# A change to a kernel

A Trainium2 kernel in Tile. Each change is traced through the code before it is run; then its result is given, and at the end why.

## The inputs

From the reference program:

~~~python
D_MODEL = 1024
BATCH = 1
SEQ = 512
DEPTH = 1
SSD_EXPAND = 2
SSD_D_INNER = SSD_EXPAND * D_MODEL
SSD_HEAD_DIM = 64
SSD_HEADS = SSD_D_INNER // SSD_HEAD_DIM
SSD_GROUPS = 4
SSD_HEADS_PER_GROUP = SSD_HEADS // SSD_GROUPS
SSD_STATE = 128
SSD_CONV = 4
SSD_CHUNK = 128
SSD_CONV_CH = SSD_D_INNER + 2 * SSD_GROUPS * SSD_STATE
SSD_DT_MIN = 0.001
SSD_DT_MAX = 0.1
DA_HEAD_DIM = 64
DA_HEADS = D_MODEL // (2 * DA_HEAD_DIM)
DA_V_DIM = 2 * DA_HEAD_DIM
DA_WIDTH = DA_HEADS * 2 * DA_HEAD_DIM
Q_BLOCK = 128
N_BRANCH = 2
D_FF = 2816
EPS = 1e-6
IN_SIZES = [SSD_D_INNER, SSD_CONV_CH, SSD_HEADS, DA_WIDTH, DA_WIDTH, DA_WIDTH, N_BRANCH * D_MODEL]
D_IN_PROJ = sum(IN_SIZES)
IN_SPLITS = np.cumsum(IN_SIZES)[:-1].tolist()
GDN_HEADS = 8
GDN_DK = 128
GDN_DV = 128
GDN_CONV = 4
GDN_CHUNK = 64
DSA_HEADS = 8
DSA_KV_HEADS = 2
DSA_DH = 128
IDX_HEADS = 8
IDX_DIM = 64
TOPK_MAX = 256
FFN_CONV = 3
GDN_QK_W = GDN_HEADS * GDN_DK
GDN_V_W = GDN_HEADS * GDN_DV
def setup_inputs(seed=0):
    out = dict(first_inputs(seed))
    for name, value in second_inputs(seed + 1).items():
        if name != "x":
            out[name + "_2"] = value
    return out
def setup_inputs(seed=0):
    import zlib
    import numpy as np
    out = dict(_drawn_inputs(seed))
    spreads = {}
    factors = {'gate_b': 7.844,
     'ssd_conv_b': 3.274,
     'ffn2_post_g': 2.987,
     'norm1_g_2': 5.691,
     'gdn_norm_g_2': 8.0,
     'idx_k_norm_g_2': 8.0,
     'branch_gate_b_2': 8.0,
     'norm2_g_2': 15.345,
     'ffn_conv_b_2': 29.912,
     'final_g_2': 23.83}
    for name, (base, spread) in spreads.items():
        noise = np.random.default_rng([zlib.crc32(name.encode()), seed]).standard_normal(out[name].shape)
        drawn = base * np.exp(spread * noise) if base else spread * noise
        out[name] = __import__('jax').numpy.asarray(drawn.astype(out[name].dtype))
    for name, factor in factors.items():
        out[name] = (out[name] * factor).astype(out[name].dtype)
    return out
~~~

## The kernel

This version passes the check below. Parts that the changes do not touch are left out, as marked.

~~~python
import math
from collections import deque
from contextlib import ExitStack
import numpy as np
import concourse.bass as bass
import concourse.tile as tile
from concourse import mybir
from concourse._compat import with_exitstack
from concourse.masks import make_identity
F32 = mybir.dt.float32
FR = mybir.dt.float32r
BF = mybir.dt.bfloat16
AF = mybir.ActivationFunctionType
OP = mybir.AluOpType
P = 128
# ... lines 16 to 41 left out
BIG = 1e30
# ... lines 43 to 79 left out
class Kern:
# ... lines 81 to 83 left out
    def __init__(self, ctx, tc, ap, out, stop=None):
        self.tc, self.nc, self.ap, self.out, self.stop = tc, tc.nc, ap, out, stop
        self.cp = ctx.enter_context(tc.tile_pool(name="const", bufs=1))
# ... lines 87 to 106 left out
    def m(self, name="m", dt=F32, shape=(P, T)):
        return self.mp.tile(list(shape), dt, name=self.nm(name), tag="m")
# ... lines 109 to 294 left out
    def rows1(self, acc, n, half, cs=ALL):
# ... lines 296 to 302 left out
        nc.scalar.activation(sd[:, i0:i1], p[:, i0:i1], AF.Sqrt,
                             bias=self.eps4[:, 0:1] if half else self.eps1[:, 0:1], scale=s / n)
# ... lines 305 to 307 left out
    def rows2(self, r, cs=ALL):
        rb = self.pss()
        for i in range(cs.start // P, cs.stop // P):
            self.nc.tensor.transpose(rb[:, i * P:(i + 1) * P], r[:, i:i + 1].to_broadcast([P, P]), self.ident)
# ... lines 312 to 318 left out
    def make_x(self, k, gname, x, cs=ALL):
# ... lines 320 to 324 left out
        nc.scalar.activation(xh, h, AF.Copy, scale=self.vec(gname, k))
# ... lines 326 to 427 left out
    def conv_silu(self, ps, name, nch, f, bias):
# ... lines 429 to 432 left out
        w = [self.vec(name, j * nch + f) for j in range(4)]
        if bias is not None:
            nc.scalar.activation(a, x, AF.Identity, scale=w[3], bias=bias)
        else:
            nc.scalar.activation(a, x, AF.Copy, scale=w[3])
        yield
        for j in (2, 1, 0):
            s = 3 - j
            nc.vector.scalar_tensor_tensor(a[:, s:], x[:, :T - s], w[j], a[:, s:], op0=OP.mult, op1=OP.add)
        yield
        nc.scalar.activation(x, a, AF.Tanh)
        yield
        nc.vector.scalar_tensor_tensor(a, x, 1.0, a, op0=OP.add, op1=OP.mult)
        return a
    def split_to(self, src, g):
        nc = self.nc
        hi = self.m("sh", FR)
        nc.scalar.activation(hi, src, AF.Copy, scale=g)
        lo = self.m("sl", FR)
        nc.vector.scalar_tensor_tensor(lo, src, g, hi.bitcast(F32), op0=OP.mult, op1=OP.subtract)
        return hi, lo
    def stack_split(self, x, eng):
        nc = self.nc
        u, v = self.m("su", FR), self.m("sv", FR)
        lo, hi = slice(0, 64), slice(64, P)
        nc.scalar.activation(u[lo], x[lo], AF.Copy)
        nc.scalar.activation(v[hi], x[hi], AF.Copy)
        yield
        eng.tensor_tensor(u[hi], x[lo], u[lo].bitcast(F32), op=OP.subtract)
        eng.tensor_tensor(v[lo], x[hi], v[hi].bitcast(F32), op=OP.subtract)
        return u, v
    def stack_dup(self, x, eng):
        nc = self.nc
        u, v, r = self.m("du", FR), self.m("dv", FR), self.m("dr", FR)
        lo, hi = slice(0, 64), slice(64, P)
        nc.scalar.activation(u[lo], x[lo], AF.Copy)
        nc.scalar.activation(v[hi], x[hi], AF.Copy)
        yield
        nc.scalar.activation(u[hi], x[lo], AF.Copy)
        nc.scalar.activation(v[lo], x[hi], AF.Copy)
        eng.tensor_tensor(r[lo], x[lo], u[lo].bitcast(F32), op=OP.subtract)
        eng.tensor_tensor(r[hi], x[hi], v[hi].bitcast(F32), op=OP.subtract)
        return u, v, r
    def stack_mm(self, ps, q, k, m, qs, w):
        r = slice(64 * m, 64 * m + 64)
        self.nc.tensor.matmul(ps[:, :w], q[m][:, qs], k[m][:, :w], start=True, stop=False)
        self.nc.tensor.matmul(ps[:, :w], q[m][r, qs], k[2][r, :w], start=False, stop=True)
    def softplus(self, v, w, out, mid):
        nc = self.nc
        a, e, s, d = (mid(w) for _ in range(4))
        nc.scalar.activation(a, v, AF.Abs)
        nc.scalar.activation(e, a, AF.Exp, scale=-1.0)
        nc.vector.tensor_scalar(s, e, 1.0, None, op0=OP.add)
        nc.scalar.activation(a, s, AF.Ln)
        nc.vector.scalar_tensor_tensor(d, s, -1.0, e, op0=OP.add, op1=OP.subtract)
        nc.vector.reciprocal(s, s)
        nc.vector.tensor_tensor(d, d, s, op=OP.mult)
        nc.vector.tensor_tensor(a, a, d, op=OP.subtract)
        nc.vector.scalar_tensor_tensor(out, v, 0.0, a, op0=OP.max, op1=OP.add)
    def keep(self, w, name, dt=F32):
        return self.sp.tile([P, w], dt, name=self.nm(name), tag=name, bufs=1)
    def mids(self):
        cur = {}
        def mid(w, dt=F32):
            t, n = cur.get(dt, (None, 4))
            if n == 4:
                t, n = self.m("mid", dt), 0
            cur[dt] = t, n + 1
            return t[:, n * P:n * P + w]
        return mid
    def row(self, name):
        o, n = ROFF[name]
        return self.pr[:, o:o + n]
    def ssd_consts(self):
        nc, cp = self.nc, self.cp
        t = self.m("ssdc")
        self.tri, self.allones = t[:, 0:P], t[:, P:2 * P]
        nc.gpsimd.memset(self.tri, 1.0)
        nc.gpsimd.affine_select(self.tri, self.tri, pattern=[[1, P]], compare_op=OP.is_ge, fill=0.0, base=0,
                                channel_multiplier=-1)
# ... lines 513 to 523 stand in the diff
            z = self.m("zl")[0:24].rearrange("p (h s) -> p h s", h=4)
            nc.gpsimd.memset(z, 1.0)
            w = self.m("zw")[0:24].rearrange("p (h s) -> p h s", h=4)
            nc.gpsimd.affine_select(w, z, pattern=[[-1, 4], [0, P]], compare_op=OP.is_equal, fill=0.0, base=-4 * half,
                                    channel_multiplier=1)
            nc.gpsimd.affine_select(z, z, pattern=[[-1, 4], [0, P]], compare_op=OP.is_equal, fill=0.0,
                                    base=-8 - 4 * half, channel_multiplier=1)
            nc.vector.tensor_tensor(self.segL[half], w, z, op=OP.add)
        z = self.m("zl")[0:24].rearrange("p (c l) -> p c l", c=4)
        w = self.m("zw")[0:24].rearrange("p (c l) -> p c l", c=4)
        nc.gpsimd.memset(z, -1.0)
        nc.gpsimd.affine_select(w, z, pattern=[[-1, 4], [0, P]], compare_op=OP.is_equal, fill=0.0, base=-16,
                                channel_multiplier=1)
        nc.gpsimd.affine_select(z, z, pattern=[[-1, 4], [0, P]], compare_op=OP.is_equal, fill=0.0, base=-20,
                                channel_multiplier=1)
        nc.vector.tensor_tensor(self.segR.rearrange("p (c l) -> p c l", c=4), w, z, op=OP.add)
        self.nega = cp.tile([P, 32], F32, name="nega")
        nc.scalar.activation(self.nega, self.row("ssd_A_log"), AF.Exp)
        nc.vector.tensor_scalar(self.nega, self.nega, -1.0, None, op0=OP.mult)
        t = self.m("ssdt").rearrange("p (i h c) -> p i h c", i=4, c=4)
        self.ssd_dt_tile, self.ssd_ea, self.ssd_dec, self.ssd_cd = (t[:, i] for i in range(4))
    def ssd_dt(self, u):
        nc = self.nc
        mid = self.mids()
        yield 2
        p = self.pss()
        self.transposes(p, [u[:, c * P:(c + 1) * P] for c in range(4)])
        v = mid(P)
        v3 = v.rearrange("p (h c) -> p h c", c=4)
        nc.vector.tensor_tensor(v3, p.rearrange("p (c x) -> p x c", c=4)[:, 0:32, :],
                                self.row("ssd_dt_bias").unsqueeze(2).to_broadcast([P, 32, 4]), op=OP.add)
        dt = self.ssd_dt_tile
        self.softplus(v, P, dt.rearrange("p h c -> p (h c)"), mid)
        a = mid(P)
        nc.vector.tensor_tensor(a.rearrange("p (h c) -> p h c", c=4), dt,
                                self.nega.unsqueeze(2).to_broadcast([P, 32, 4]), op=OP.mult)
        yield 5
        p = self.pss()
        nc.tensor.matmul(p[:, 0:P], self.tri, a, start=True, stop=True)
        nc.tensor.matmul(p[:, P:2 * P], self.allones, a, start=True, stop=True)
        ac = mid(P)
        nc.vector.tensor_copy(ac, p[:, 0:P])
        d = mid(P)
        nc.vector.tensor_tensor(d, p[:, P:2 * P], ac, op=OP.subtract)
        nc.scalar.activation(self.ssd_dec.rearrange("p h c -> p (h c)"), d, AF.Exp)
        nc.scalar.activation(self.ssd_cd.rearrange("p h c -> p (h c)"), p[:, P:2 * P], AF.Exp)
        nc.scalar.activation(self.ssd_ea.rearrange("p h c -> p (h c)"), ac, AF.Exp)
        yield 2
        p = self.pss()
        nc.tensor.transpose(p[:, 0:P], ac, self.ident)
        hi, lo = mid(P, FR), mid(P, FR)
        nc.scalar.activation(hi, p[:, 0:P], AF.Copy)
        nc.vector.tensor_tensor(lo, p[:, 0:P], hi.bitcast(F32), op=OP.subtract)
        nc.sync.dma_start(self.dseg[0], hi.bitcast(F32))
        nc.sync.dma_start(self.dseg[1], lo.bitcast(F32))
    def ssd_rows(self, g):
        nc = self.nc
        for i in range(2):
            nc.sync.dma_start(self.segR.bitcast(F32)[8 * i:8 * i + 8, :].rearrange("h (c l) -> h c l", c=4),
                              self.dseg[i].rearrange("(h c) l -> h c l", c=4)[8 * g:8 * g + 8])
            for j in range(2):
                nc.sync.dma_start(self.segL[j].bitcast(F32)[16 + 4 * i:20 + 4 * i],
                                  self.dseg[i].rearrange("(h c) l -> c h l", c=4)[:, 8 * g + 4 * j:8 * g + 4 * j + 4, :])
    def ssd_group(self, g, st):
        nc = self.nc
        hs = slice(8 * g, 8 * g + 8)
        def bc(t, c):
            return t[:, hs, c].unsqueeze(2).to_broadcast([P, 8, 64])
        def v8(t):
            return t.rearrange("p (h d) -> p h d", h=8)
        ch = [slice(c * P, (c + 1) * P) for c in range(4)]
        yield from self.after("dt", ("g", g - 1))
        while not ("B" in st and "C" in st and all(x is not None for x in st["x"])):
            yield WAIT
        BT, CT, xf = st["B"], st["C"], st["x"]
        self.ssd_rows(g)
        pb = self.pss()
        self.transposes(pb, [BT[:, s] for s in ch])
        bt = self.m("bt")
        nc.scalar.activation(bt, pb, AF.Copy)
        pc = self.pss()
        for s in ch:
# ... lines 606 to 611 stand in the diff
            px = self.pss()
            self.transposes(px, [xf[j][:, ch[c]] for j in range(4)])
            x, d = self.m("X"), self.m("Dx")
            nc.vector.tensor_tensor(v8(x), v8(px), bc(self.ssd_dt_tile, c), op=OP.mult)
            nc.vector.tensor_tensor(v8(d), v8(px), self.row("ssd_D")[:, hs].unsqueeze(2).to_broadcast([P, 8, 64]),
                                    op=OP.mult)
            X.append(x)
            Dx.append(d)
            if c < 3:
                t = self.m("xd")
                nc.gpsimd.tensor_tensor(v8(t), v8(x), bc(self.ssd_dec, c), op=OP.mult)
                xd.append(t)
            yield
# ... lines 625 to 636 stand in the diff
                ps = self.pss()
                nc.tensor.matmul(ps, bt[:, ch[c]], xd[c], start=True, stop=True)
                S.append(self.m("S"))
                if c == 0:
                    nc.vector.tensor_copy(S[0], ps)
                else:
                    nc.vector.tensor_tensor(S[c], Sd, ps, op=OP.add)
                if c < 2:
                    Sd = self.m("Sd")
                    nc.gpsimd.tensor_tensor(v8(Sd), v8(S[c]), bc(self.ssd_cd, c + 1), op=OP.mult)
            yield
        yield 2
        ss = self.sp.tile([P, 4], F32, name=self.nm("ss"), tag="ssdss", bufs=2)
        y = []
        for c in range(4):
            yd = self.pss()
            for h in range(8):
                nc.tensor.matmul(yd[:, h * 64:(h + 1) * 64], M[h][:, ch[c]], X[c][:, h * 64:(h + 1) * 64],
                                 start=True, stop=True)
            t = self.m("y")
            if c == 0:
                nc.vector.tensor_tensor(t, yd, Dx[c], op=OP.add)
            else:
                yo = self.pss()
                nc.tensor.matmul(yo, CT[:, ch[c]], S[c - 1], start=True, stop=True)
                nc.vector.tensor_tensor(Dx[c], Dx[c], yd, op=OP.add)
                nc.vector.tensor_tensor(v8(t), v8(yo), bc(self.ssd_ea, c), op=OP.mult)
                nc.vector.tensor_tensor(t, t, Dx[c], op=OP.add)
            y.append(t)
            yield
        for c in range(4):
            while len(st["z"]) < 4:
                yield WAIT
            nc.vector.scalar_tensor_tensor(y[c], y[c], self.rhalf[:, c:c + 1], st["z"][c], op0=OP.mult, op1=OP.mult)
            sq = self.m("sq")
            nc.scalar.activation(sq, y[c], AF.Square, accum_out=ss[:, c:c + 1])
            if c % 2:
                yield
        r = self.rpow(ss, 512)
        yield 4
        for c in range(4):
            nc.vector.tensor_scalar(y[c], y[c], r[:, c:c + 1], None, op0=OP.mult)
        yield 2
        st["yT"] = []
        for j in range(4):
            pt = self.pss()
            self.transposes(pt, [y[c][:, ch[j]] for c in range(4)])
            st["yT"].append(self.split_to(pt, self.vec("ssd_norm_g", 4 * g + j)))
            yield
    def rpow(self, ss, n):
        w = ss.shape[1]
        v, r = self.small(w), self.small(w)
        self.nc.vector.tensor_scalar(v, ss, 1.0 / n, EPS, op0=OP.mult, op1=OP.add)
        self.nc.gpsimd.tensor_tensor(r, v, self.mhalf.to_broadcast([P, w]), op=OP.pow)
        return r
    def att_consts(self):
        nc, cp = self.nc, self.cp
        self.dist = self.m("dist")
        nc.gpsimd.iota(self.dist, pattern=[[-1, T]], base=384, channel_multiplier=1,
                       allow_small_or_imprecise_dtypes=True)
        self.pmask = self.m("pmask")
        nc.gpsimd.memset(self.pmask, 0.0)
        nc.gpsimd.affine_select(self.pmask, self.pmask, pattern=[[-1, T]], compare_op=OP.is_ge, fill=BIG, base=384,
                                channel_multiplier=1)
        t = self.m("t")
        dots = self.small(2)
        for i in range(2):
            nc.vector.tensor_tensor(t[:, 0:64], self.row(f"da_lambda_q{i + 1}"), self.row(f"da_lambda_k{i + 1}"),
                                    op=OP.mult)
            nc.vector.tensor_reduce(dots[:, i:i + 1], t[:, 0:64], axis=mybir.AxisListType.X, op=OP.add)
        nc.scalar.activation(dots, dots, AF.Exp)
        self.neglam = cp.tile([P, 1], F32, name="neglam")
        lam_init = 0.8 - 0.6 * math.exp(-0.3 * 0)
        nc.vector.tensor_tensor(self.neglam, dots[:, 1:2], dots[:, 0:1], op=OP.subtract)
        nc.vector.tensor_scalar(self.neglam, self.neglam, -lam_init, None, op0=OP.add)
        self.subg = cp.tile([P, 1], F32, name="subg")
        nc.vector.tensor_scalar(self.subg, self.vec("da_subln_g", 0), 1.0 - lam_init, None, op0=OP.mult)
    def att_head(self, h, st):
        nc = self.nc
        yield
# ... lines 717 to 731 left out
        def scores(i):
# ... lines 733 to 735 left out
            for m in range(2):
# ... lines 737 to 739 left out
                nc.vector.tensor_tensor_reduce(e[:, :w], ps[:, :w], nb[:, off:], scale=0.125, scalar=3e38,
                                               op0=OP.add, op1=OP.min, accum_out=mn[:, m:m + 1])
                nc.scalar.activation(e[:, :w], e[:, :w], AF.Exp, scale=-1.0, bias=mn[:, m:m + 1],
# ... lines 743 to 790 left out
        nc.vector.tensor_tensor(o.rearrange("p (i e) -> p i e", i=4), po.rearrange("p (i e) -> p i e", i=4),
                                r.unsqueeze(2).to_broadcast([P, 4, P]), op=OP.mult)
# ... lines 793 to 796 left out
    def mixer1_seq(self):
# ... lines 798 to 818 left out
        def ev_z(g):
            def ev(i, ps):
                t = self.m("zt")
                nc.scalar.activation(t, ps, AF.Tanh, scale=self.rhalf[:, i:i + 1])
# ... lines 823 to 847 left out
        def ev_gate(b, f, gt):
            def ev(ps):
                t = self.m("gt")
                nc.vector.tensor_tensor(t, ps, self.rb, op=OP.mult)
                nc.scalar.activation(t, t, AF.Tanh, scale=0.5, bias=self.vec("gate_b", 8 * b + f))
# ... lines 853 to 857 left out
        def ev_att(f, gt):
            def ev(ps):
# ... lines 860 to 865 left out
                nc.scalar.activation(hi, t, AF.Copy, scale=0.5)
# ... lines 867 to 905 left out
    def mix2_consts(self):
# ... lines 907 to 920 left out
        self.segmb = self.keep(64, "segm", BF)
        nc.vector.tensor_copy(self.segmb, c[1][:, P:P + 64])
        self.gL = [self.m("gL", FR)[0:12].rearrange("p (h s) -> p h s", h=4) for _ in range(2)]
        for i in range(2):
            nc.vector.tensor_copy(self.gL[i], c[1][0:12, 192:320].unsqueeze(1).to_broadcast([12, 4, P]))
# ... lines 926 to 932 left out
        nc.vector.tensor_copy(z[:, 0:256].rearrange("p (c i) -> p c i", c=4),
                              c[1][0:12, 320:324].unsqueeze(2).to_broadcast([12, 4, 64]))
# ... lines 935 to 937 left out
        nc.scalar.activation(self.nega2, self.row("gdn_a_log_2"), AF.Exp)
        nc.vector.tensor_scalar(self.nega2, self.nega2, -1.0, None, op0=OP.mult)
    def misc_rows(self, u):
# ... lines 941 to 956 left out
        nc.vector.tensor_tensor(hc(v), th[:, 64:72, :],
                                self.row("gdn_dt_bias_2").unsqueeze(2).to_broadcast([P, 8, 4]), op=OP.add)
        g = mid(32)
        self.softplus(v, 32, g, mid)
        nc.vector.tensor_tensor(hc(g), hc(g), self.nega2.unsqueeze(2).to_broadcast([P, 8, 4]), op=OP.mult)
        beta = self.beta = keep("beta")
        nc.scalar.activation(hc(beta), th[:, 72:80, :], AF.Tanh, scale=0.5)
# ... lines 964 to 974 left out
        nc.scalar.activation(self.gdec, d, AF.Exp)
        nc.scalar.activation(self.geG, G[:, 0:32], AF.Exp)
        nc.scalar.activation(self.gdl, p[:, 64:128], AF.Exp)
# ... lines 978 to 996 left out
        nc.vector.tensor_tensor(x4[:, :, 0:64], ikv, mean.unsqueeze(2).to_broadcast([P, 4, 64]), op=OP.add)
# ... lines 998 to 1002 left out
        nc.vector.tensor_tensor(x4[:, :, 0:64], x4[:, :, 0:64], r.unsqueeze(2).to_broadcast([P, 4, 64]), op=OP.mult)
        nc.vector.tensor_tensor(x4[:, :, 0:64], x4[:, :, 0:64],
                                self.row("idx_k_norm_g_2").unsqueeze(1).to_broadcast([P, 4, 64]), op=OP.mult)
# ... lines 1006 to 1024 left out
    def gdn_pre(self, h, st, pair):
# ... lines 1026 to 1029 left out
        def bc(t):
            return t[:, 4 * h:4 * h + 4].unsqueeze(2).to_broadcast([P, 4, P])
# ... lines 1032 to 1045 left out
        nc.gpsimd.tensor_tensor(r, v, self.mhalf.to_broadcast([P, 8]), op=OP.pow)
# ... lines 1047 to 1049 left out
        nc.tensor.matmul(pe[:, 0:256].rearrange("p (c i) -> p c i", c=4), self.identb,
                         self.segmb.unsqueeze(1).to_broadcast([P, 4, 64]), start=False, stop=True)
        GB = v4(self.m("GB"))
        pe8 = pe.rearrange("p (c i) -> p c i", c=8)
        nc.scalar.activation(GB[:, :, 64:128], pe8[:, 0:4, :], AF.Exp)
        nc.vector.tensor_tensor(GB[:, :, 0:64], GB[:, :, 64:128], pe8[:, 4:8, :], op=OP.mult)
        nc.gpsimd.tensor_tensor(GB[:, :, 0:64], GB[:, :, 0:64], self.strict.unsqueeze(1).to_broadcast([P, 4, 64]),
# ... lines 1057 to 1063 left out
        for c in range(4):
            nc.scalar.activation(kn[:, ch[c]], tk[:, ch[c]], AF.Copy, scale=r[:, 4 + c:5 + c])
        nc.vector.tensor_tensor(v4(qn), v4(tq), r[:, 0:4].unsqueeze(2).to_broadcast([P, 4, P]), op=OP.mult)
# ... lines 1067 to 1093 left out
    def gdn_solve(self, A):
# ... lines 1095 to 1113 left out
        for j in range(30, -1, -1):
# ... lines 1115 to 1118 left out
            nc.vector.tensor_tensor(t3, W3[:, m0:, j:], c.unsqueeze(1).to_broadcast([P, mn, n]), op=OP.mult)
# ... lines 1120 to 1135 left out
    def gdn_group(self, hs, H):
# ... lines 1137 to 1141 left out
        def rep(t, n=8):
            return t.unsqueeze(1).to_broadcast([P, n, 64])
# ... lines 1144 to 1172 left out
        for b in range(2):
            for t, o in ((self.gbeG, R[b]), (self.beta, Vb[b])):
                f = t[:, 4 * hs[2 * b]:4 * hs[2 * b] + 8]
                nc.gpsimd.tensor_tensor(v8(o), v8(V[b]), f.unsqueeze(2).to_broadcast([P, 8, 64]), op=OP.mult)
        Vw = R
        yield YE
        for a, h in enumerate(hs):
# ... lines 1180 to 1190 left out
            nc.gpsimd.tensor_tensor(k3, k3, self.gdec[:, 4 * h:4 * h + 4].unsqueeze(2).to_broadcast([P, 4, P]),
# ... lines 1192 to 1206 left out
        for c in range(4):
            vn = self.m("vn")
            po = self.pss()
            for e in range(2):
# ... lines 1211 to 1238 left out
                if nx < 7:
                    Sd = self.m("Sd")
                    dl = self.gdl.rearrange("p (e h c) -> p e h c", e=2, c=4)[:, nx % 2, hs[0]:hs[0] + 4, nx // 2]
                    nc.gpsimd.tensor_tensor(Sd.rearrange("p (a d) -> p a d", a=4),
                                            S.rearrange("p (a d) -> p a d", a=4),
                                            dl.unsqueeze(2).to_broadcast([P, 4, P]), op=OP.mult)
# ... lines 1245 to 1251 left out
            nc.vector.tensor_tensor(o.rearrange("p (a d) -> p a d", a=4), po.rearrange("p (a d) -> p a d", a=4),
                                    rr.unsqueeze(2).to_broadcast([P, 4, P]), op=OP.mult)
            on.append(o)
        yield 4
        for a, h in enumerate(hs):
# ... lines 1257 to 1259 left out
            nc.scalar.activation(H[h]["oT"], pt, AF.Copy, scale=self.vec("gdn_norm_g_2", 0))
            yield
    def dsa_index(self, iq):
# ... lines 1263 to 1269 left out
        for i in range(1, 4):
            w = (i + 1) * P
            acc = self.m("acc")
            for h in range(8):
# ... lines 1274 to 1276 left out
                nc.scalar.activation(t[:, :w], p[:, :w], AF.Relu)
# ... lines 1278 to 1283 left out
            nc.gpsimd.affine_select(acc[:, ch[i]], acc[:, ch[i]], pattern=[[-1, P]], compare_op=OP.is_ge, fill=-BIG,
                                    base=0, channel_multiplier=1)
# ... lines 1286 to 1288 left out
            for it in range(16):
                m8 = self.small(8)
                nc.vector.max(m8, src[:, :w])
                if it < 15:
                    nc.vector.match_replace(wk[:, :w], m8, src[:, :w], -3 * BIG)
# ... lines 1294 to 1307 left out
            nc.vector.tensor_scalar(gt[:, :w], gt[:, :w], -BIG, BIG, op0=OP.mult, op1=OP.add)
            self.dmask.append(gt)
            yield
    def dsa_head(self, h, st, KV):
# ... lines 1312 to 1318 left out
        def scores(i):
# ... lines 1320 to 1324 left out
            nc.vector.tensor_tensor_reduce(e[:, :w], ps[:, :w], self.dmask[i][:, :w], scale=P ** -0.5, scalar=3e38,
                                           op0=OP.add, op1=OP.min, accum_out=mn)
            nc.scalar.activation(e[:, :w], e[:, :w], AF.Exp, scale=-1.0, bias=mn, accum_out=sm)
# ... lines 1328 to 1362 left out
    def mixer2_seq(self):
# ... lines 1364 to 1417 left out
        def ev_gate(b, h):
            def ev(ps):
                t = self.m("gt")
                nc.vector.tensor_tensor(t, ps, self.rb, op=OP.mult)
                nc.scalar.activation(t, t, AF.Tanh, scale=0.5, bias=self.vec("branch_gate_b_2", 8 * b + h))
# ... lines 1423 to 1429 left out
        def combine(h):
# ... lines 1431 to 1440 left out
            nc.scalar.activation(hi, t, AF.Copy, scale=0.5)
# ... lines 1442 to 1503 left out
    def ffn_conv_tasks(self, wu, wd):
        A, st = {}, {}
        nc = self.nc
        def ev_up(f, gate):
            def ev(ps):
# ... lines 1509 to 1513 left out
                nc.scalar.activation(a, x, AF.Identity, scale=w[2], bias=self.vec("ffn_conv_b_2", c))
# ... lines 1515 to 1552 left out
    def consts(self):
        nc = self.nc
        self.pr = self.cp.tile([P, NR], F32, name="pr")
        a = self.ap["pr"]
        nc.sync.dma_start(self.pr, bass.AP(tensor=a.tensor, offset=a.offset, ap=[[0, P], [1, NR]]))
        self.ident = self.cp.tile([P, P], F32, name="ident")
        make_identity(nc, self.ident)
        self.ones = self.cp.tile([P, 2], F32, name="ones")
        nc.vector.memset(self.ones, 1.0)
        self.mhalf = self.cp.tile([P, 1], F32, name="mhalf")
        nc.vector.memset(self.mhalf, -0.5)
        self.eps1 = self.cp.tile([P, 1], F32, name="eps1")
        nc.vector.memset(self.eps1, EPS)
        self.eps4 = self.cp.tile([P, 1], F32, name="eps4")
# ... lines 1567 to 1572 left out
    def build(self):
# ... lines 1574 to 1583 left out
        self.pv = self.cp.tile([P, NV], F32, name="pv")
# ... lines 1585 to 1648 left out
def _shape_constants():
# ... lines 1650 to 1657 left out
    c[:, 512:640] = np.where(j <= i, 0, BIG)
    c[:, 640:704] = np.where(m >= r, 0, -BIG)
# ... lines 1660 to 1718 left out
~~~

## The check

Each version is built for the chip and then run in the instruction-level simulator with its race detector on. The run must end, and the outputs must be finite and agree with the reference within bounds. A version can fail by a data race, a semaphore race, a deadlock, NaN or inf, wrong values, a read of memory that it has not written, or a refusal by the build. The simulator fills memory that was never written with NaN and refuses most reads of bytes that still belong to an earlier tile. Tile gives a tile its slot at its first write; tiles of one tag take their slots in the order in which the code first writes them, while other ready work may be reordered; a deadlock over slots is found when the kernel is built.

## Change 1, to the kernel above

~~~diff
--- before.py
+++ after.py
@@ -513,11 +513,6 @@
         nc.gpsimd.memset(self.allones, 1.0)
         self.identb = cp.tile([P, P], BF, name="identb")
         nc.vector.tensor_copy(self.identb, self.ident)
-        self.maskb = cp.tile([P, P], BF, name="maskb")
-        t = self.m("t")[:, 0:P]
-        nc.gpsimd.memset(t, 0.0)
-        nc.gpsimd.affine_select(t, t, pattern=[[1, P]], compare_op=OP.is_ge, fill=-BIG, base=0, channel_multiplier=-1)
-        nc.vector.tensor_copy(self.maskb, t)
         self.segL = [self.m("segL", FR)[0:24].rearrange("p (h s) -> p h s", h=4) for _ in range(2)]
         self.segR = self.m("segR", FR)[0:24]
         for half in range(2):
@@ -606,6 +601,8 @@
             nc.tensor.matmul(pc[:, s], BT[:, s], CT[:, s], start=True, stop=True)
         CB = self.m("cb")
         nc.scalar.activation(CB, pc, AF.Copy)
+        nc.gpsimd.affine_select(CB, CB, pattern=[[0, 4], [1, P]], compare_op=OP.is_ge, fill=0.0, base=0,
+                                channel_multiplier=-1)
         yield 3
         X, Dx, xd = [], [], []
         for c in range(4):
@@ -625,12 +622,10 @@
         M, S = [], []
         for h in range(8):
             pe = self.pss()
-            nc.tensor.matmul(pe, self.segL[h // 4][:, h % 4, :], self.segR, start=True, stop=False)
-            nc.tensor.matmul(pe.rearrange("p (c l) -> p c l", c=4), self.identb,
-                             self.maskb.unsqueeze(1).to_broadcast([P, 4, P]), start=False, stop=True)
+            nc.tensor.matmul(pe, self.segL[h // 4][:, h % 4, :], self.segR, start=True, stop=True)
             e = self.m("M")
             nc.scalar.activation(e, pe, AF.Exp)
-            nc.vector.tensor_tensor(e, e, CB, op=OP.mult)
+            nc.vector.scalar_tensor_tensor(e, e, 1.0, CB, op0=OP.min, op1=OP.mult)
             M.append(e)
             if h % 2 and h < 7:
                 c = h // 2
~~~

### Trace

1. The hunks, in order.
- Hunk 1 removes `self.maskb` (const pool, bf16 [128,128]), one tag "m" tile `t`, its GpSimd `memset` and `affine_select`, and the VectorE copy into `maskb`.
- Hunk 2 adds a GpSimd `affine_select` in place on `CB` (tag "m", SBUF, fp32 [128,512]), with fill 0.0.
- Hunk 3 removes the mask matmul into `pe`, turns the `segL`/`segR` matmul into `start=True, stop=True`, and replaces `e * CB` with `min(e, 1.0) * CB`. The `Exp` line between them is unchanged.

2. Hunk 1. Is `maskb` still read? Its only printed reader is the matmul that hunk 3 removes. The printed mask matmul in `gdn_pre` uses `self.identb` and `self.segmb`; `identb` is still written by `tensor_copy(self.identb, self.ident)`, and `segmb` is written in `mix2_consts`. The lines left out cannot be searched for another use. The kernel writes no explicit semaphores in this block, so no hand-written wait leaves with it. Tag "m" loses one tile and the const pool loses 256 B per partition, so space only shrinks.

3. Hunk 2, legality. `CB = self.m("cb")` comes from `self.mp` with default shape (P, T). `ch` has four slices of 128, so T = 512. `activation(CB, pc, AF.Copy)` evacuates PSUM into it. The Trainium skill (PSUM — Partial Sum Buffer) states that GpSimd cannot touch PSUM; the new instruction names only `CB`, never `pc`. The pattern `[[0, 4], [1, P]]` counts 4 × 128 = 512 elements, which equals the free size. `CB` is passed flat, while the other two-level patterns in `ssd_consts` get rearranged views; the Trainium skill does not say whether the builder wants matching dims, and the element counts agree.

4. Hunk 2, values and order. With `base=0`, `channel_multiplier=-1`, the tested value at partition p, chunk c, column l is l − p. It keeps l ≥ p and fills 0.0 elsewhere, the same predicate as the removed mask (`pattern=[[1, P]]`, same multiplier), repeated over four chunks by the step 0. At p = 0 all columns stay, at p = 64 columns 64..127, at p = 127 column 127 only. ScalarE writes `CB`, GpSimd rewrites it, VectorE reads it; all three go through the tile `CB`, so Tile records the dependencies. The next GpSimd instruction in the group, `tensor_tensor(v8(t), v8(x), ...)`, touches `xd`, `X` and `ssd_dec`, not `CB`. The masked triangle of `CB` is exactly 0.0.

5. Hunk 3, the PSUM group. One matmul with start and stop writes all of `pe`: stationary `segL[h // 4][:, h % 4, :]` is [24,128], moving `segR` is [24,512], output [128,512] fp32, one bank. Every element is overwritten, so no stale sum enters.

6. What `pe` holds. Rows 0..7 and 8..15 of `segR` are loaded by `ssd_rows` with hi and lo of the cumulative sum `ac` for heads 8g..8g+7, laid out (c, l). In `segL[half]`, rows 4·half + h and 8 + 4·half + h are 1 and select the head. Rows 16..19 and 20..23 of `segL[j]` hold hi and lo of `ac` per chunk, and the same rows of `segR` hold −1 in the matching chunk (`memset(z, -1.0)`, bases −16 and −20). So pe[s, (c, l)] = ac[h,c,l] − ac[h,c,s].

7. The sign. `a = dt * nega`, with `dt` from `softplus` (positive) and `nega = -exp(ssd_A_log)` (negative). The matmul with `self.tri` gives ac[m] = sum of a[k] for k ≤ m, which falls along the chunk. For l ≥ s, pe ≤ 0 and exp lies in [0, 1]. For l < s, pe = sum of |a[k]| for k = l+1..s, positive, with up to 127 terms at s = 127, l = 0. Before the change the second matmul added `-BIG` = −1e30 there and `Exp` gave 0. After it, `nc.scalar.activation(e, pe, AF.Exp)` receives the raw positive sums.

8. Can that exp overflow? fp32 exp passes the largest finite value at about 88.7. Over 127 terms that needs a mean dt·A of 88.7 / 127 ≈ 0.70. The constants give `SSD_DT_MIN = 0.001`, `SSD_DT_MAX = 0.1`. The draw of `ssd_A_log` and `ssd_dt_bias` is in lines left out. If A reaches about 16, as is customary for this layer, a head with dt near 0.1 gives 1.6 × 127 ≈ 203. A middle head with dt 0.01 and A 8 gives about 10, exp ≈ 2.6e4, finite. The bias is not the whole of dt: `v3` is the projection plus `ssd_dt_bias`, and softplus of a spread input raises the mean above the bias value. With 32 heads and 4 chunks, 128 sums are formed, and one above 88.7 suffices. A head with A = 10 needs a mean dt of 0.07, inside the stated range. Overflow to +inf in the tile `e` is likely for at least one head, though it rests on draws that are not printed.

9. What follows the inf? `scalar_tensor_tensor(e, e, 1.0, CB, op0=OP.min, op1=OP.mult)` computes min(+inf, 1.0) = 1.0, then 1.0 × 0.0 = 0.0 in the masked triangle. In the kept triangle exp ≤ 1 up to rounding of the hi/lo sum, so the clamp changes values only by rounding; on the diagonal pe ≈ 0 and e ≈ 1. The operand form (in0, scalar, in1) matches `scalar_tensor_tensor(out, v, 0.0, a, op0=OP.max, op1=OP.add)` in `softplus`, and both SBUF inputs start at partition 0. So `M[h]`, as read by `matmul(yd[...], M[h][:, ch[c]], ...)`, is finite and equals the old M, and no inf reaches `y`.

10. Does the intermediate inf count? The check lists NaN or inf as a failure, and the option reads "in an output or on the way". The activation writes +inf into SBUF as an instruction output, and the VectorE instruction reads it as an input, before the clamp acts. The unchanged `Exp` calls printed for this layer take arguments ≤ 0 (`d`, `ac`, `-|v|`) or small parameters, so the passing code offers no case of a tolerated inf. The Trainium skill does not say how the simulator treats a non-finite intermediate. The wording of the check points at a stop on the `Exp`.

11. Weighing. No race, slot problem or unwritten read comes from the printed lines. A build refusal over the flat `CB` with a two-level pattern would come first but has no printed support. The final values are sound by step 9. The remaining fault is +inf from the unmasked `Exp` at l < s, which depends on data and not on schedule, and would be met in the first group holding a head whose chunk sum passes 88.7. A pass needs either all 128 sums below that or tolerance of an inf that `min` removes. The forecast is a failure by inf on the way, with a pass as the main alternative.

Verdict before the run: it produces NaN or inf (chance of passing: 42 in 100).

### Result

The version produced NaN or inf.

~~~text
NonfiniteError: dt.float32@pq738_4245_set:[[512, 128], [1, 512]]_acted has 3991 nonfinite elements, 6.08978271484375%
~~~

## Trying a fix

Steps 8 and 10 found this: the unmasked `Exp` overflows where l < s. The message's `_acted` tensor, of 128 by 512, fits `e`; its 3991 nonfinite elements are 6.09 percent of 65536. The repair must bound the argument before `Exp`; the later `OP.min` is too late.

~~~diff
--- before.py
+++ after.py
@@ -625,6 +625,7 @@
             nc.tensor.matmul(pe, self.segL[h // 4][:, h % 4, :], self.segR, start=True, stop=True)
             e = self.m("M")
-            nc.scalar.activation(e, pe, AF.Exp)
-            nc.vector.scalar_tensor_tensor(e, e, 1.0, CB, op0=OP.min, op1=OP.mult)
+            nc.vector.tensor_scalar(e, pe, 0.0, None, op0=OP.min)
+            nc.scalar.activation(e, e, AF.Exp)
+            nc.vector.tensor_tensor(e, e, CB, op=OP.mult)
             M.append(e)
             if h % 2 and h < 7:
~~~

With `pe` limited to 0 before `Exp`, every result stays near or below 1, and the zeros of `CB` remove the triangle l < s. Kept entries have arguments at or below 0 apart from rounding. No tile is added; VectorE instead of ScalarE makes the first write of `e`, and Tile orders the three steps through it. The remaining risk is a second fault in the in-place `affine_select` on `CB`, hidden until now. Chance of passing: 90 in 100.

The patched version passed the check.

The run confirms that bounding `pe` before `Exp` passes the whole check, the in-place `affine_select` on `CB` included; the patched version was not run on a chip. The patch cures the fault: the overflow no longer arises. The mask matmul and `maskb` stay removed. It gives up the fused clamp and multiply, so VectorE has two instructions per head where the change had one. No other printed place shows the same slip.

## Why change 1 failed

The rule that decides the case comes from the message: a non-finite activation result stops the run, whatever clamp follows. The `Exp` line also stands in the passing kernel, where the `identb`/`maskb` matmul protected it by adding `-BIG` at l < s. By the code's arithmetic only the checker objects: min(inf, 1.0) × 0.0 = 0.0, so `M` stays finite (not run on a chip).

The trace in hindsight. Step 7 gave the sign of the unmasked sums, and it holds; steps 8 and 10 decided the forecast. Step 8 rested on a guess (A near 16), since the draws of `ssd_A_log` and `ssd_dt_bias` are left out; the message settles that overflow occurs, not which draw brings it about. Step 10 rested on the check's naming NaN or inf as a failure; the message settles that an intermediate inf stops the run. Step 3's doubt over the flat `CB` is settled: the version built, and the patched version passes with that line unchanged. Step 2 could not search left-out lines for `maskb`; the patched version does not restore it and passes. Step 9's finite `M` was not reached in the failing version, and the patched version clamps elsewhere, so its pass does not test that step's clamp.

To carry over. When a change moves a mask from an additive −BIG before `Exp` to a multiplicative zero after it, work out the sign and largest size of the argument in the masked region. Where `Exp` could overflow there, the argument must be bounded before `Exp`, because the simulator stops on the inf before a later `min` removes it.
